# A change to a kernel

A Trainium2 kernel in Tile for eight cores. Each change is traced through the code before it is run; then its result is given, and at the end why.

## The inputs

From the reference program:

~~~python
D_MODEL = 1024
BATCH = 1
SEQ = 512
DEPTH = 1
CHUNK = 64
HEAD_DIM = 64
N_HEADS_SB = 8
N_HEADS_CA = 8
D_SB = N_HEADS_SB * HEAD_DIM
D_CA = N_HEADS_CA * HEAD_DIM
D_MIX = D_SB + D_CA
QUERY_BLOCK = 128
LEFT_CHUNKS = 8
BAND = (LEFT_CHUNKS + 1) * CHUNK
REL_CLIP = 128
N_GROUPS = 4
EXPERTS_PER_GROUP = 8
TOP_K = 2
D_EXPERT = 256
LN_EPS = 1e-5
DEEPNORM_ALPHA = (2.0 * DEPTH) ** 0.25
DEEPNORM_BETA = (8.0 * DEPTH) ** -0.25
kernel_name = "hybrid_stickbreak_chunkrel_hmoe_deepnorm"
_drawn_inputs = setup_float32
def setup_float32(seed: int = 0) -> dict:
    key = jax.random.key(0)
    ks = jax.random.split(key, 16)
    f32 = jnp.float32
    d = D_MODEL
    x = jax.random.normal(ks[0], (BATCH, SEQ, d), f32)
    w_in = jax.random.normal(ks[1], (DEPTH, d, 3 * D_SB + 3 * D_CA), f32) * d ** -0.5
    col_scale = jnp.concatenate([
        jnp.ones((2 * D_SB,), f32), jnp.full((D_SB,), DEEPNORM_BETA, f32),
        jnp.ones((2 * D_CA,), f32), jnp.full((D_CA,), DEEPNORM_BETA, f32)])
    w_in = w_in * col_scale
    w_out = jax.random.normal(ks[2], (DEPTH, D_MIX, d), f32) * D_MIX ** -0.5 * DEEPNORM_BETA
    rel_bias = jax.random.normal(ks[3], (DEPTH, N_HEADS_CA, 2 * REL_CLIP + 1), f32) * 0.1
    ln1_g = 1.0 + 0.01 * jax.random.normal(ks[4], (DEPTH, d), f32)
    ln1_b = 0.01 * jax.random.normal(ks[5], (DEPTH, d), f32)
    w_group = jax.random.normal(ks[6], (DEPTH, d, N_GROUPS), f32) * d ** -0.5
    b_group = 0.01 * jax.random.normal(ks[7], (DEPTH, N_GROUPS), f32)
    w_expert = jax.random.normal(ks[8], (DEPTH, N_GROUPS, d, EXPERTS_PER_GROUP), f32) * d ** -0.5
    b_expert = 0.01 * jax.random.normal(ks[9], (DEPTH, N_GROUPS, EXPERTS_PER_GROUP), f32)
    eshape = (DEPTH, N_GROUPS, EXPERTS_PER_GROUP)
    w_gate = jax.random.normal(ks[10], eshape + (d, D_EXPERT), f32) * d ** -0.5
    w_up = jax.random.normal(ks[11], eshape + (d, D_EXPERT), f32) * d ** -0.5 * DEEPNORM_BETA
    w_down = jax.random.normal(ks[12], eshape + (D_EXPERT, d), f32) * D_EXPERT ** -0.5 * DEEPNORM_BETA
    ln2_g = 1.0 + 0.01 * jax.random.normal(ks[13], (DEPTH, d), f32)
    ln2_b = 0.01 * jax.random.normal(ks[14], (DEPTH, d), f32)
    return {"x": x, "w_in": w_in, "w_out": w_out, "rel_bias": rel_bias,
            "ln1_g": ln1_g, "ln1_b": ln1_b, "w_group": w_group, "b_group": b_group,
            "w_expert": w_expert, "b_expert": b_expert, "w_gate": w_gate, "w_up": w_up,
            "w_down": w_down, "ln2_g": ln2_g, "ln2_b": ln2_b}
def setup_float32(seed=0):
    import zlib
    import numpy as np
    out = dict(_drawn_inputs(seed))
    spreads = {}
    factors = {'rel_bias': 8.0,
     'ln1_g': 4.53,
     'ln1_b': 4.153,
     'b_group': 8.0,
     'b_expert': 8.0,
     'ln2_g': 5.481,
     'ln2_b': 5.744}
    for name, (base, spread) in spreads.items():
        noise = np.random.default_rng([zlib.crc32(name.encode()), seed]).standard_normal(out[name].shape)
        drawn = base * np.exp(spread * noise) if base else spread * noise
        out[name] = __import__('jax').numpy.asarray(drawn.astype(out[name].dtype))
    for name, factor in factors.items():
        out[name] = (out[name] * factor).astype(out[name].dtype)
    return out
def setup_inputs():
    return {k: jnp.asarray(v).astype(jnp.bfloat16) for k, v in setup_float32(0).items()}
~~~

## The kernel

This version passes the check below. Parts that the changes do not touch are left out, as marked.

~~~python
import concourse.bass as bass
from concourse import mybir
from concourse.kernels.custom_comms.operand import get_peer_info
from concourse.libnrt import ArmIdentity
F32 = mybir.dt.float32
BF = mybir.dt.bfloat16
I32 = mybir.dt.int32
U32 = mybir.dt.uint32
ACT = mybir.ActivationFunctionType
ALU = mybir.AluOpType
ALPHA = 2.0 ** 0.25
EPS = 1e-5
GROUPS = [list(range(8))]
AX = ("core_a", "core_b", "hbm")
C = 64
def input_shard_spec():
    e = (None, ("core_a", "core_b"), "hbm", None, None)
    return {
        "w_gate": e,
        "w_up": e,
        "w_down": e,
        "rel_bias": (None, AX, None),
    }
def kernel(tc, ins, outs):
    nc = tc.nc
    out = outs[0]
    V, S, P, T = nc.vector, nc.scalar, nc.gpsimd, nc.tensor
    with tc.sbuf_pool(name="sb", bufs=1) as sb, tc.psum_pool(name="ps", bufs=7) as psp, tc.tile_pool(
        name="dr", bufs=1, space=bass.MemoryType.DRAM
    ) as dr:
        def bank(name, dtype=F32):
            n = 512 if dtype == F32 else 1024
            return psp.tile([128, n], dtype, name=name, tag="ps")
        S.preload_act_table_set("natural_log_exp_and_others")
        ones_b = sb.tile([128, 128], BF, name="ones_b")
        V.memset(ones_b[:], 1.0)
        fill = sb.tile([128, 512], BF, name="fill")
        V.memset(fill[:], 0.0)
        wm = psp.tile([128, 512], F32, name="wm", tag="wm", bufs=1)
        def warm(n, after=None, sync=False):
            i = None
            for _ in range(n):
                i = T.matmul(wm[:], lhsT=ones_b[:], rhs=fill[:], start=True, stop=True, skip_group_check=True)
                if after is not None:
                    tc.add_manual_dep(
                        i.ins, after.ins.name,
                        mybir.DependencyInfo(
                            mybir.DependencyClass.Sync if sync else mybir.DependencyClass.NoSync,
                            mybir.DependencyReason.DATA if sync else mybir.DependencyReason.DATA,
                        ),
                        reason="warm",
                    )
            return i
        rb = sb.tile([1, 640], BF, name="rb")
        S.dma_start(out=rb[:, 0:257], in_=ins["rel_bias"][0, :, :])
        def hold(i, after):
            tc.add_manual_dep(
                i.ins, after.ins.name, mybir.DependencyInfo(mybir.DependencyClass.Sync, mybir.DependencyReason.DATA), reason="hold"
            )
        x_sb = sb.tile([128, 4, 1024], BF, name="x_sb")
        for t in range(4):
            (nc.sync, S)[t % 2].dma_start(out=x_sb[:, t], in_=ins["x"][0, t * 128 : (t + 1) * 128, :])
        pid = nc.sync.partition_id()
        idb = sb.tile([128, 128], BF, name="idb")
        P.affine_select(out=idb[:], in_=ones_b[:], pattern=[[-1, 128]], compare_op=ALU.is_equal, fill=0.0, base=0, channel_multiplier=1)
        warm(4)
        P.tensor_copy(out=rb[:, 257:640], in_=rb[:, 256:257].to_broadcast([1, 383]))
        ext = dr.tile([1, 640], BF, name="ext")
        P.dma_start(out=ext[:], in_=rb[:])
        e_ap = ext[:]
        flip = sb.tile([128, 512], BF, name="flip")
        flipd = P.dma_start(out=flip[:], in_=bass.AP(tensor=e_ap.tensor, offset=e_ap.offset + 1, ap=[[1, 128], [1, 512]]))
        w_in = sb.tile([128, 8, 3, 2, 64], BF, name="w_in")
        w_in_v = ins["w_in"][0].rearrange("(k p) c -> p k c", p=128)
        for m in range(3):
            for s2 in range(2):
                nc.sync.dma_start(out=w_in[:, :, m, s2], in_=w_in_v[:, :, bass.ds(pid * 64 + (s2 * 3 + m) * 512, 64)])
        xres = sb.tile([128, 2, 256], BF, name="xres")
        for q in range(4):
# ... lines 80 to 83 left out
        w_out = sb.tile([128, 8, 1024], BF, name="w_out")
# ... lines 85 to 91 left out
        gb = {}
        for nm in ("ln1_g", "ln1_b", "ln2_g", "ln2_b"):
            gb[nm] = sb.tile([128, 256], BF, name=nm)
        wr_bf = sb.tile([128, 4, 4, 2, 8], BF, name="wr_bf")
        wgr_bf = sb.tile([128, 4, 2, 4], BF, name="wgr_bf")
        gcol = sb.tile([128, 2, 4, 2], BF, name="gcol")
        bcol = sb.tile([128, 8], BF, name="bcol")
        br_bf = sb.tile([64, 36], BF, name="br_bf")
        wg = sb.tile([128, 4, 8, 256], BF, name="wg")
        wu = sb.tile([128, 4, 8, 256], BF, name="wu")
        wd = sb.tile([128, 4, 2, 1024], BF, name="wd")
        def load_small():
            for q in range(4):
                nc.sync.dma_start(
                    out=wr_bf[:, q].rearrange("p g j e -> p g (j e)"),
                    in_=ins["w_expert"][0].rearrange("g (q p j) e -> q p g (j e)", q=4, p=128)[q],
                )
            nc.sync.dma_start(out=wgr_bf[:].rearrange("p h j g -> p h (j g)"), in_=ins["w_group"][0].rearrange("(h p j) g -> p h (j g)", h=4, p=128))
            for n, nm in enumerate(("ln1_g", "ln1_b")):
                nc.sync.dma_start(out=gcol[:, n], in_=ins[nm][0].rearrange("(h p j) -> p h j", h=4, p=128))
            nc.sync.dma_start(out=bcol[:], in_=ins["ln1_b"][0].rearrange("(k p) -> p k", p=128))
            nc.sync.dma_start(out=br_bf[:, 0:4], in_=ins["b_group"][0, :].partition_broadcast(64))
            nc.sync.dma_start(out=br_bf[:, 4:36], in_=ins["b_expert"][0].rearrange("g e -> (g e)").partition_broadcast(64))
            for nm in ("ln1_g", "ln1_b", "ln2_g", "ln2_b"):
                for q in range(4):
                    nc.sync.dma_start(out=gb[nm][q * 32 : (q + 1) * 32], in_=ins[nm][0, q * 256 : (q + 1) * 256].partition_broadcast(32))
        def load_experts(which, after=None):
            for w, e in which:
                src = {"g": "w_gate", "u": "w_up", "d": "w_down"}[w]
                dst = {"g": wg, "u": wu, "d": wd}[w]
                i = nc.sync.dma_start(out=dst[:, e], in_=ins[src][0, 0, e].rearrange("(k p) f -> p k f", p=128))
                if after is not None:
                    hold(i, after)
        load_small()
        load_experts([("g", 0), ("u", 0), ("g", 1), ("u", 1), ("g", 2)])
        ones_f = sb.tile([128, 128], F32, name="ones_f")
        P.memset(ones_f[:], 1.0)
        neg_b = sb.tile([128, 128], BF, name="neg_b")
        V.memset(neg_b[:], -1.0)
        idf = sb.tile([128, 128], F32, name="idf")
        P.affine_select(out=idf[:], in_=ones_f[:], pattern=[[-1, 128]], compare_op=ALU.is_equal, fill=0.0, base=0, channel_multiplier=1)
        mlt = sb.tile([128, 128], BF, name="mlt")
        P.affine_select(out=mlt[:], in_=ones_b[:], pattern=[[1, 128]], compare_op=ALU.is_gt, fill=0.0, base=0, channel_multiplier=-1)
        ntri = sb.tile([128, 128], BF, name="ntri")
        P.affine_select(out=ntri[:], in_=neg_b[:], pattern=[[-1, 128]], compare_op=ALU.is_gt, fill=0.0, base=0, channel_multiplier=1)
        pairc = sb.tile([128, 32], F32, name="pairc")
        V.reduce_sum(out=pairc[:], in_=idf[:].rearrange("p (q t) -> p t q", q=4), axis=mybir.AxisListType.X)
        pair = sb.tile([128, 4, 32], F32, name="pair")
# ... lines 140 to 142 left out
        iota8 = sb.tile([64, 8], F32, name="iota8")
        P.iota(iota8[:], pattern=[[1, 8]], base=0, channel_multiplier=0, allow_small_or_imprecise_dtypes=True)
        iota1 = sb.tile([128, C], BF, name="iota1")
        P.iota(iota1[:], pattern=[[1, C]], base=1, channel_multiplier=0, allow_small_or_imprecise_dtypes=True)
        strip = sb.tile([128, 512], BF, name="strip")
        def router_consts():
            wr = sb.tile([128, 4, 2, 36], F32, name="wr")
            wb = sb.tile([128, 4, 2, 36], F32, name="wb")
# ... lines 151 to 160 left out
            sums = sb.tile([128, 2, 36], F32, name="sums")
# ... lines 162 to 165 left out
            s10 = sb.tile([64, 2, 36], F32, name="s10")
            V.tensor_copy(out=s10[:, 0], in_=psum[0:64, 0:36])
            V.tensor_tensor(out=s10[:, 1], in0=psum[0:64, 36:72], in1=br_bf[:], op=ALU.add)
            bcf = sb.tile([128, 8], F32, name="bcf")
            V.tensor_copy(out=bcf[:], in_=bcol[:])
            return wr, s10, bcf
        qs = sb.tile([128, 512], BF, name="qs")
        qc = sb.tile([128, 512], BF, name="qc")
        P.memset(qs[64:128], 0.0)
        P.memset(qc[0:64], 0.0)
        anti = sb.tile([128, 128], BF, name="anti")
        P.affine_select(out=anti[:], in_=ones_b[:], pattern=[[1, 128]], compare_op=ALU.is_equal, fill=0.0, base=-127, channel_multiplier=1)
        epst = sb.tile([128, 1], F32, name="epst")
        V.memset(epst[:], EPS)
        negbig = sb.tile([128, 128], BF, name="negbig")
        bigc = sb.tile([128, 128], BF, name="bigc")
        V.memset(bigc[:], -1e30)
        P.affine_select(out=negbig[:], in_=bigc[:], pattern=[[-1, 128]], compare_op=ALU.is_ge, fill=0.0, base=0, channel_multiplier=1)
        xT = sb.tile([128, 8, 512], BF, name="xT")
        for t in range(4):
            pt = bank("pt", BF)
            for k in range(8):
                T.transpose(pt[:, k * 128 : (k + 1) * 128], x_sb[:, t, k * 128 : (k + 1) * 128], idb[:])
            src = pt[:].rearrange("p (k t) -> p k t", k=8)
            V.tensor_copy(out=xT[:, 0:4, t * 128 : (t + 1) * 128], in_=src[:, 0:4])
            S.copy(out=xT[:, 4:8, t * 128 : (t + 1) * 128], in_=src[:, 4:8])
        warm(4)
        kk = sb.tile([128, 512], BF, name="kk")
        pq, pk = bank("pq"), bank("pk")
        for k in range(8):
            T.matmul(pq[:], lhsT=w_in[:, k, 0], rhs=xT[:, k], start=k == 0, stop=k == 7)
        V.tensor_scalar(out=qs[0:64], in0=pq[0:64], scalar1=0.125, scalar2=None, op0=ALU.mult)
        S.mul(qc[64:128], pq[64:128], 0.125)
        for k in range(8):
            T.matmul(pk[:], lhsT=w_in[:, k, 1], rhs=xT[:, k], start=k == 0, stop=k == 7)
        V.tensor_copy(out=kk[:], in_=pk[:])
        vv = sb.tile([128, 4, 192], BF, name="vv")
        V.memset(vv[:, :, 64:128], 1.0)
        LEN = [512, 384, 256, 128]
        PIECES = [[(0, 0)], [(1, 0), (3, 384)], [(2, 0)]]
        WID = [512, 512, 256]
        where = {i: (b, o) for b, pc in enumerate(PIECES) for i, o in pc}
        kw = dict(stop=True, skip_group_check=True)
        yall = sb.tile([128, 8, 64], BF, name="yall")
        xall = sb.tile([128, 4, 1024], BF, name="xall")
        cwm = sb.tile([128, 4, 4], F32, name="cwm")
        recv = sb.tile([128, 2, 8, 256], BF, name="recv")
        oall = sb.tile([128, 2, 8, 256], BF, name="oall")
        with tc.collective(
            replica_groups=GROUPS, shared_outs=[yall[:], xall[:], cwm[:], recv[:], oall[:]], sems=8
        ) as cc:
# ... lines 217 to 224 left out
            ez = [sb.tile([128, 512], F32, name=f"ez{b}") for b in range(3)]
            sp = [sb.tile([128, 512], F32, name=f"sp{b}") for b in range(3)]
            spb = [sb.tile([128, 512], BF, name=f"spb{b}") for b in range(3)]
            for b in range(3):
                w = WID[b]
                S.activation(out=ez[b][:, 0:w], in_=z[b][:, 0:w], func=ACT.Exp)
                V.tensor_scalar(out=ez[b][:, 0:w], in0=ez[b][:, 0:w], scalar1=2.0**60, scalar2=None, op0=ALU.min)
            for b in range(3):
                w = WID[b]
                S.activation(out=ez[b][:, 0:w], in_=ez[b][:, 0:w], func=ACT.Ln, bias=1.0)
                V.tensor_tensor(out=sp[b][:, 0:w], in0=z[b][:, 0:w], in1=ez[b][:, 0:w], op=ALU.max)
                for i, o in PIECES[b]:
                    L = LEN[i]
                    lastspb = P.affine_select(
                        out=spb[b][:, o : o + L], in_=sp[b][:, o : o + L], pattern=[[1, L]], compare_op=ALU.is_gt,
                        fill=0.0, base=0, channel_multiplier=-1,
                    )
            pv = bank("pv")
            for i in range(4):
                for k in range(8):
                    T.matmul(
                        pv[:, i * 128 : (i + 1) * 128], lhsT=xT[:, k, i * 128 : (i + 1) * 128], rhs=w_in[:, k, 2],
                        start=k == 0, stop=k == 7,
                    )
            pv_v = pv[:].rearrange("p (i c) -> p i c", i=4)
            V.tensor_copy(out=vv[:, :, 0:64], in_=pv_v[:, :, 0:64])
            S.copy(out=vv[:, :, 128:192], in_=pv_v[:, :, 64:128])
            pstrip = bank("pstrip")
            T.matmul(pstrip[:], lhsT=anti[:], rhs=flip[:], start=True, stop=True)
            S.copy(out=strip[:], in_=pstrip[:])
            P.memset(strip[64:128, 0:64], -1e30)
            negm = sb.tile([128, 4], BF, name="negm")
            mx = sb.tile([128, 4], F32, name="mx")
            for j in (3, 2, 1, 0):
                a = bank(f"a{j}")
                n = 128 * (j + 1)
                T.matmul(a[:, 0:n], lhsT=qc[:, j * 128 : (j + 1) * 128], rhs=kk[:, 0:n], start=True, **kw)
                for i in range(j + 1):
                    T.matmul(
                        a[:, i * 128 : (i + 1) * 128], lhsT=strip[:, (j - i) * 128 : (j - i + 1) * 128], rhs=idb[:],
                        start=False, **kw,
                    )
                V.reduce_max(out=mx[:, j : j + 1], in_=a[:, 0:n], axis=mybir.AxisListType.X)
            V.tensor_scalar(out=negm[:], in0=mx[:], scalar1=-1.0, scalar2=None, op0=ALU.mult)
            for b in range(3):
                for i, o in PIECES[b]:
                    T.matmul(z[b][:, o : o + 128], lhsT=idb[:], rhs=negbig[:], start=False, **kw)
                    for j in range(i, 4):
# ... lines 273 to 278 left out
            wt = [sb.tile([128, 512], BF, name=f"wt{b}") for b in range(3)]
# ... lines 280 to 284 left out
            pexp = [sb.tile([128, 512], BF, name=f"pe{b}") for b in range(3)]
            for b, pc in enumerate(PIECES):
                for n, (i, o) in enumerate(pc):
                    L = LEN[i]
# ... lines 289 to 299 left out
            yT = sb.tile([128, 512], BF, name="yT")
# ... lines 301 to 306 left out
            rs = sb.tile([128, 512], F32, name="rs")
            S.activation(out=rs[64:128], in_=pc_[0:64], func=ACT.Ln)
            S.activation(out=rs[64:128], in_=rs[64:128], func=ACT.Exp, scale=-1.0)
            V.tensor_tensor(out=yT[64:128], in0=pc_[64:128], in1=rs[64:128], op=ALU.mult)
            py = bank("py")
            for i in range(4):
                b, o = where[i]
                last = T.matmul(
                    py[0:64, i * 128 : 512], lhsT=vv[:, i, 0:64], rhs=wt[b][:, o : o + LEN[i]], start=i == 0, **kw
                )
            warm(8, last)
            V.tensor_copy(out=yT[0:64], in_=py[0:64])
            n = cc.remote_dma_broadcast_einops(
                yall[:], yT[:].rearrange("p (s f) -> p s f", s=8), remote_sem=sems[0], rearrange="R P S F -> S P R F"
            )
            cc.wait_inc(sems[0], n, acquire=[yall[:]])
            with tc.issue_after(lastspb.ins), tc.issue_after(lastsub.ins):
                wr, s10, bcf = router_consts()
            pm = bank("pm")
            for k in range(8):
                for u in range(2):
                    for q in range(4):
                        first = T.matmul(
                            pm[q * 32 : (q + 1) * 32, u * 256 : (u + 1) * 256], lhsT=yall[:, k, u * 32 : (u + 1) * 32],
                            rhs=w_out[:, k, q * 256 : (q + 1) * 256], start=k == 0 and u == 0, **kw, tile_position=(0, q * 32),
                        )
                        if k == 0 and u == 0 and q == 0:
                            load_experts([("u", 2), ("g", 3), ("u", 3)], after=first)
            def moments(pre, zz, mom, u):
                junk = sb.tile([128, 256], F32, name=f"{pre}jk{u}")
                S.activation(out=junk[:], in_=zz, func=ACT.Square, accum_out=mom[:, 2 * u + 1 : 2 * u + 2])
            def inv_std(pre, ms, n):
                v = ms[:].rearrange("p (n k) -> p n k", k=2)
                sq = sb.tile([ms.shape[0], n], F32, name=pre + "sq")
                V.tensor_tensor(out=sq[:], in0=v[:, :, 0], in1=v[:, :, 0], op=ALU.mult)
                nv = sb.tile([ms.shape[0], n], F32, name=pre + "nv")
                V.tensor_tensor(out=nv[:], in0=sq[:], in1=v[:, :, 1], op=ALU.subtract)
                rstd = sb.tile([ms.shape[0], n], F32, name=pre + "rs")
                S.activation(out=rstd[:], in_=nv[:], func=ACT.Ln, scale=-1.0, bias=epst[0 : ms.shape[0]])
                S.activation(out=rstd[:], in_=rstd[:], func=ACT.Exp, scale=-0.5)
                return rstd
            pair_l = pair[:].rearrange("p q t -> p (q t)")
            z1 = sb.tile([128, 2, 256], F32, name="z1")
            mom1 = sb.tile([128, 4], F32, name="mom1")
            ptr = bank("ptr")
            zT = sb.tile([128, 2, 2, 128], F32, name="zT")
            for u in range(2):
                V.scalar_tensor_tensor(
                    out=z1[:, u], in0=xres[:, u], scalar=ALPHA, in1=pm[:, u * 256 : (u + 1) * 256], op0=ALU.mult, op1=ALU.add,
                    accum_out=mom1[:, 2 * u : 2 * u + 1],
                )
                moments("l1", z1[:, u], mom1, u)
                for j in range(2):
                    T.transpose(ptr[:, (u * 2 + j) * 128 : (u * 2 + j + 1) * 128], z1[:, u, bass.ds(j, 128, 2)], idf[:])
            S.copy(out=zT[:, 0].rearrange("p j t -> p (j t)"), in_=ptr[:, 0:256])
            V.tensor_copy(out=zT[:, 1].rearrange("p j t -> p (j t)"), in_=ptr[:, 256:512])
            pst1 = bank("pst1")
            T.matmul(pst1[:, 0:4], lhsT=pair_l, rhs=mom1[:], start=True, **kw)
            for r in range(4):
                T.matmul(
                    pst1[r * 32 : (r + 1) * 32, 4:6], lhsT=pair[:, 0], rhs=mom1[:, (r % 2) * 2 : (r % 2) * 2 + 2], start=False, **kw,
                    tile_position=(0, r * 32),
                )
            ms = sb.tile([128, 6], F32, name="ms")
            V.tensor_copy(out=ms[:], in_=pst1[:, 0:6])
            rstd = inv_std("l1", ms, 3)
            pl = bank("pl")
            for q in range(4):
                for j in range(2):
                    for u in range(2):
                        lastl = T.matmul(
                            pl[u * 32 : (u + 1) * 32, 0:36], lhsT=zT[:, u, j, q * 32 : (q + 1) * 32], rhs=wr[:, q, j],
                            start=q == 0 and j == 0, **kw, tile_position=(0, u * 32),
                        )
            xg = sb.tile([128, 2, 256], F32, name="xg")
            x1b = sb.tile([128, 2, 256], BF, name="x1b")
            for u in range(2):
                V.scalar_tensor_tensor(
                    out=xg[:, u], in0=z1[:, u], scalar=ms[:, 2 * u : 2 * u + 1], in1=gb["ln1_g"][:], op0=ALU.subtract, op1=ALU.mult
                )
            for u in range(2):
                S.activation(out=x1b[:, u], in_=xg[:, u], func=ACT.Copy, scale=rstd[:, u : u + 1])
            ns = []
            for u in range(2):
# ... lines 391 to 396 left out
                ))
            warm(20, lastl)
            nmu = sb.tile([64, 1], F32, name="nmu")
            V.tensor_scalar(out=nmu[:], in0=ms[0:64, 4:5], scalar1=-1.0, scalar2=None, op0=ALU.mult)
            lgt = sb.tile([64, 36], F32, name="lgt")
            V.scalar_tensor_tensor(out=lgt[:], in0=s10[:, 0], scalar=nmu[:], in1=pl[0:64, 0:36], op0=ALU.mult, op1=ALU.add)
            lg = sb.tile([64, 36], F32, name="lg")
            V.scalar_tensor_tensor(out=lg[:], in0=lgt[:], scalar=rstd[0:64, 2:3], in1=s10[:, 1], op0=ALU.mult, op1=ALU.add)
            gm = sb.tile([64, 1], F32, name="gm")
            V.reduce_max(out=gm[:], in_=lg[:, 0:4], axis=mybir.AxisListType.X)
            selm = sb.tile([64, 4, 8], F32, name="selm")
            V.scalar_tensor_tensor(
                out=selm[:], in0=lg[:, 0:4].unsqueeze(2).to_broadcast([64, 4, 8]), scalar=gm[:],
                in1=lg[:, 4:36].rearrange("p (g e) -> p g e", g=4), op0=ALU.is_ge, op1=ALU.mult,
            )
            sel = sb.tile([64, 8], F32, name="sel")
            V.reduce_sum(out=sel[:], in_=selm[:].rearrange("p g e -> p e g"), axis=mybir.AxisListType.X)
            em8 = sb.tile([64, 8], F32, name="em8")
            V.max(out=em8[:], in_=sel[:])
            nm = sb.tile([64, 2], F32, name="nm")
            V.tensor_scalar(out=nm[:, 0:1], in0=em8[:, 0:1], scalar1=-1.0, scalar2=None, op0=ALU.mult)
            V.tensor_scalar(out=nm[:, 1:2], in0=gm[:], scalar1=-1.0, scalar2=None, op0=ALU.mult)
            ee = sb.tile([64, 8], F32, name="ee")
            eei = S.activation(out=ee[:], in_=sel[:], func=ACT.Exp, bias=nm[:, 0:1])
            eg = sb.tile([64, 4], F32, name="eg")
            gs = sb.tile([64, 1], F32, name="gs")
            e2i = S.activation(out=eg[:], in_=lg[:, 0:4], func=ACT.Exp, bias=nm[:, 1:2], accum_out=gs[:])
            with tc.issue_after(e2i.ins), tc.issue_after(eei.ins):
                S.preload_act_table(ACT.Silu)
            w2 = sb.tile([64, 8], F32, name="w2")
            sw = sb.tile([64, 1], F32, name="sw")
            V.scalar_tensor_tensor(
                out=w2[:], in0=sel[:], scalar=em8[:, 1:2], in1=ee[:], op0=ALU.is_ge, op1=ALU.mult, accum_out=sw[:]
            )
            den = sb.tile([64, 1], F32, name="den")
            V.tensor_tensor(out=den[:], in0=sw[:], in1=gs[:], op=ALU.mult)
            c1 = sb.tile([64, 1], F32, name="c1")
            V.reciprocal(out=c1[:], in_=den[:])
            gc = sb.tile([64, 4], F32, name="gc")
            V.tensor_scalar(out=gc[:], in0=lg[:, 0:4], scalar1=gm[:], scalar2=c1[:], op0=ALU.is_ge, op1=ALU.mult)
            cw = sb.tile([64, 4, 8], F32, name="cw")
            cwi = V.tensor_tensor(
                out=cw[:], in0=gc[:].unsqueeze(2).to_broadcast([64, 4, 8]),
                in1=w2[:].unsqueeze(1).to_broadcast([64, 4, 8]), op=ALU.mult,
            )
            x1 = sb.tile([128, 2, 256], F32, name="x1")
            with tc.issue_after(cwi.ins):
                for u in range(2):
                    V.scalar_tensor_tensor(
                        out=x1[:, u], in0=xg[:, u], scalar=rstd[:, u : u + 1], in1=gb["ln1_b"][:], op0=ALU.mult, op1=ALU.add
                    )
            n = cc.remote_dma_broadcast_einops(
                cwm[:], cw[:].rearrange("p g e -> p (g e)"), remote_sem=sems[3],
                rearrange="R (b a) (S e) -> S (R a) b e", sizes={"a": 16, "e": 4},
            )
            cc.wait_inc(sems[3], n, acquire=[cwm[:]])
            for u in range(2):
                cc.wait_inc(sems[1 + u], ns[u], acquire=[xall[:, 2 * u : 2 * u + 2]])
            mask = sb.tile([128, 4, 4], BF, name="mask")
            V.tensor_scalar(out=mask[:], in0=cwm[:], scalar1=0.0, scalar2=None, op0=ALU.is_gt)
            cwb = sb.tile([128, 4, 4], BF, name="cwb")
            V.tensor_copy(out=cwb[:], in_=cwm[:])
            pp = bank("pp")
            T.matmul(pp[:, 0:16], lhsT=mlt[:], rhs=mask[:].rearrange("p b e -> p (b e)"), start=True, **kw)
            for b in range(3):
                T.matmul(
                    pp[:, (b + 1) * 4 : 16], lhsT=ones_b[:], rhs=mask[:, b : b + 1, :].to_broadcast([128, 3 - b, 4]),
                    start=False, **kw,
                )
            pos = sb.tile([128, 4, 4], BF, name="pos")
# ... lines 467 to 470 left out
            sel_t = sb.tile([128, 4, 4, C], BF, name="sel_t")
            for b in range(4):
                V.tensor_tensor(
                    out=sel_t[:, b], in0=iota1[:].unsqueeze(1).to_broadcast([128, 4, C]),
                    in1=pos[:, b].unsqueeze(2).to_broadcast([128, 4, C]), op=ALU.is_equal,
                )
            xe = sb.tile([128, 8, 4 * C], BF, name="xe")
            for d2 in range(4):
                px = bank("px")
                for dd in range(2):
                    d = d2 * 2 + dd
                    for b in range(4):
                        first = T.matmul(
                            px[:, dd * 256 : (dd + 1) * 256], lhsT=xall[:, b, d * 128 : (d + 1) * 128],
                            rhs=sel_t[:, b].rearrange("p e c -> p (e c)"), start=b == 0, stop=b == 3,
                        )
                        if d == 0 and b == 0:
                            load_experts([("d", 0), ("d", 1), ("d", 2), ("d", 3)], after=first)
                for dd in range(2):
                    d = d2 * 2 + dd
                    if dd == 0:
                        V.tensor_scalar(
                            out=xe[:, d], in0=px[:, dd * 256 : (dd + 1) * 256], scalar1=bcf[:, d : d + 1], scalar2=None, op0=ALU.add
                        )
                    else:
                        S.activation(out=xe[:, d], in_=px[:, dd * 256 : (dd + 1) * 256], func=ACT.Identity, bias=bcf[:, d : d + 1])
            hid = sb.tile([128, 2, 4, C], BF, name="hid")
            osb = sb.tile([128, 2, 1024], BF, name="osb")
            for q in range(2):
# ... lines 500 to 509 left out
                if q == 0:
# ... lines 511 to 517 left out
                    ws = sb.tile([128, 2], F32, name="ws")
# ... lines 519 to 522 left out
                    selT = sb.tile([128, 2, 4, 128], BF, name="selT")
# ... lines 524 to 531 left out
                sg = sb.tile([128, 2, 2, C], F32, name=f"sg{q}")
# ... lines 533 to 551 left out
            ysb = sb.tile([128, 4, 1024], BF, name="ysb")
            nr = []
            for u in range(2):
                nu = 0
                for h in range(2):
                    for b in (2 * u, 2 * u + 1):
# ... lines 558 to 563 left out
                        else:
                            lastc = S.copy(out=dst, in_=py2[:])
                    for q in (2 * h, 2 * h + 1):
                        nu += cc.remote_dma_broadcast_einops(
                            recv[q * 32 : (q + 1) * 32, u], ysb[:, 2 * u : 2 * u + 2, q * 256 : (q + 1) * 256],
                            remote_sem=sems[4 + u], rearrange="R (S a) c f -> S (c a) R f", sizes={"a": 16},
                        )
                nr.append(nu)
            warm(6, lasty)
            with tc.issue_after(lastc.ins):
                S.preload_act_table_set("natural_log_exp_and_others")
            for u in range(2):
                cc.wait_inc(sems[4 + u], nr[u], acquire=[recv[:, u]])
            z2 = sb.tile([128, 2, 256], F32, name="z2")
            ob = sb.tile([128, 2, 256], BF, name="ob")
            for u in range(2):
                pr = bank("pr")
                for r in range(8):
                    T.matmul(pr[:, 0:256], lhsT=idb[:], rhs=recv[:, u, r], start=r == 0, stop=r == 7)
                mom = sb.tile([128, 2], F32, name=f"mom2{u}")
                V.scalar_tensor_tensor(
                    out=z2[:, u], in0=x1[:, u], scalar=ALPHA, in1=pr[:, 0:256], op0=ALU.mult, op1=ALU.add, accum_out=mom[:, 0:1]
                )
                moments(f"l2{u}", z2[:, u], mom, 0)
                pst2 = bank("pst2")
                T.matmul(pst2[:, 0:2], lhsT=pair_l, rhs=mom[:], start=True, stop=True)
                m2 = sb.tile([128, 2], F32, name=f"m2{u}")
                V.tensor_copy(out=m2[:], in_=pst2[:, 0:2])
                r2 = inv_std(f"l2{u}", m2, 1)
                V.scalar_tensor_tensor(
                    out=z2[:, u], in0=z2[:, u], scalar=m2[:, 0:1], in1=gb["ln2_g"][:], op0=ALU.subtract, op1=ALU.mult
                )
                V.scalar_tensor_tensor(out=ob[:, u], in0=z2[:, u], scalar=r2[:], in1=gb["ln2_b"][:], op0=ALU.mult, op1=ALU.add)
            engines = [mybir.EngineType.Pool, mybir.EngineType.SP, mybir.EngineType.Activation]
            for arm in tc.SwitchCoreId(engines, n=256):
# ... lines 599 to 616 left out
~~~

## The check

Each version is built for the chip and then run in the instruction-level simulator with its race detector on. The run must end, and the outputs must be finite and agree with the reference within bounds. A version can fail by a data race, a semaphore race, a deadlock, NaN or inf, wrong values, a read of memory that it has not written, or a refusal by the build. The simulator fills memory that was never written with NaN and refuses most reads of bytes that still belong to an earlier tile. Tile gives a tile its slot at its first write; tiles of one tag take their slots in the order in which the code first writes them, while other ready work may be reordered; a deadlock over slots is found when the kernel is built.

## Change 1, to the kernel above

~~~diff
--- before.py
+++ after.py
@@ -63,7 +63,7 @@
         pid = nc.sync.partition_id()
         idb = sb.tile([128, 128], BF, name="idb")
         P.affine_select(out=idb[:], in_=ones_b[:], pattern=[[-1, 128]], compare_op=ALU.is_equal, fill=0.0, base=0, channel_multiplier=1)
-        warm(4)
+        warm(5)
         P.tensor_copy(out=rb[:, 257:640], in_=rb[:, 256:257].to_broadcast([1, 383]))
         ext = dr.tile([1, 640], BF, name="ext")
         P.dma_start(out=ext[:], in_=rb[:])
@@ -112,9 +112,6 @@
             nc.sync.dma_start(out=bcol[:], in_=ins["ln1_b"][0].rearrange("(k p) -> p k", p=128))
             nc.sync.dma_start(out=br_bf[:, 0:4], in_=ins["b_group"][0, :].partition_broadcast(64))
             nc.sync.dma_start(out=br_bf[:, 4:36], in_=ins["b_expert"][0].rearrange("g e -> (g e)").partition_broadcast(64))
-            for nm in ("ln1_g", "ln1_b", "ln2_g", "ln2_b"):
-                for q in range(4):
-                    nc.sync.dma_start(out=gb[nm][q * 32 : (q + 1) * 32], in_=ins[nm][0, q * 256 : (q + 1) * 256].partition_broadcast(32))
         def load_experts(which, after=None):
             for w, e in which:
                 src = {"g": "w_gate", "u": "w_up", "d": "w_down"}[w]
@@ -123,7 +120,10 @@
                 if after is not None:
                     hold(i, after)
         load_small()
-        load_experts([("g", 0), ("u", 0), ("g", 1), ("u", 1), ("g", 2)])
+        load_experts([("g", 0), ("u", 0), ("g", 1)])
+        for nm in ("ln1_g", "ln1_b", "ln2_g", "ln2_b"):
+            for q in range(4):
+                nc.sync.dma_start(out=gb[nm][q * 32 : (q + 1) * 32], in_=ins[nm][0, q * 256 : (q + 1) * 256].partition_broadcast(32))
         ones_f = sb.tile([128, 128], F32, name="ones_f")
         P.memset(ones_f[:], 1.0)
         neg_b = sb.tile([128, 128], BF, name="neg_b")
@@ -189,7 +189,6 @@
             src = pt[:].rearrange("p (k t) -> p k t", k=8)
             V.tensor_copy(out=xT[:, 0:4, t * 128 : (t + 1) * 128], in_=src[:, 0:4])
             S.copy(out=xT[:, 4:8, t * 128 : (t + 1) * 128], in_=src[:, 4:8])
-        warm(4)
         kk = sb.tile([128, 512], BF, name="kk")
         pq, pk = bank("pq"), bank("pk")
         for k in range(8):
@@ -198,7 +197,12 @@
         S.mul(qc[64:128], pq[64:128], 0.125)
         for k in range(8):
             T.matmul(pk[:], lhsT=w_in[:, k, 1], rhs=xT[:, k], start=k == 0, stop=k == 7)
-        V.tensor_copy(out=kk[:], in_=pk[:])
+        V.tensor_copy(out=kk[:, 0:256], in_=pk[:, 0:256])
+        S.copy(out=kk[:, 256:512], in_=pk[:, 256:512])
+        pstrip = bank("pstrip")
+        T.matmul(pstrip[:], lhsT=anti[:], rhs=flip[:], start=True, stop=True)
+        S.copy(out=strip[:], in_=pstrip[:])
+        P.memset(strip[64:128, 0:64], -1e30)
         vv = sb.tile([128, 4, 192], BF, name="vv")
         V.memset(vv[:, :, 64:128], 1.0)
         LEN = [512, 384, 256, 128]
@@ -239,20 +243,6 @@
                         out=spb[b][:, o : o + L], in_=sp[b][:, o : o + L], pattern=[[1, L]], compare_op=ALU.is_gt,
                         fill=0.0, base=0, channel_multiplier=-1,
                     )
-            pv = bank("pv")
-            for i in range(4):
-                for k in range(8):
-                    T.matmul(
-                        pv[:, i * 128 : (i + 1) * 128], lhsT=xT[:, k, i * 128 : (i + 1) * 128], rhs=w_in[:, k, 2],
-                        start=k == 0, stop=k == 7,
-                    )
-            pv_v = pv[:].rearrange("p (i c) -> p i c", i=4)
-            V.tensor_copy(out=vv[:, :, 0:64], in_=pv_v[:, :, 0:64])
-            S.copy(out=vv[:, :, 128:192], in_=pv_v[:, :, 64:128])
-            pstrip = bank("pstrip")
-            T.matmul(pstrip[:], lhsT=anti[:], rhs=flip[:], start=True, stop=True)
-            S.copy(out=strip[:], in_=pstrip[:])
-            P.memset(strip[64:128, 0:64], -1e30)
             negm = sb.tile([128, 4], BF, name="negm")
             mx = sb.tile([128, 4], F32, name="mx")
             for j in (3, 2, 1, 0):
@@ -266,6 +256,16 @@
                     )
                 V.reduce_max(out=mx[:, j : j + 1], in_=a[:, 0:n], axis=mybir.AxisListType.X)
             V.tensor_scalar(out=negm[:], in0=mx[:], scalar1=-1.0, scalar2=None, op0=ALU.mult)
+            pv = bank("pv")
+            for i in range(4):
+                for k in range(8):
+                    T.matmul(
+                        pv[:, i * 128 : (i + 1) * 128], lhsT=xT[:, k, i * 128 : (i + 1) * 128], rhs=w_in[:, k, 2],
+                        start=k == 0, stop=k == 7,
+                    )
+            pv_v = pv[:].rearrange("p (i c) -> p i c", i=4)
+            S.copy(out=vv[:, :, 128:192], in_=pv_v[:, :, 64:128])
+            V.tensor_copy(out=vv[:, :, 0:64], in_=pv_v[:, :, 0:64])
             for b in range(3):
                 for i, o in PIECES[b]:
                     T.matmul(z[b][:, o : o + 128], lhsT=idb[:], rhs=negbig[:], start=False, **kw)
@@ -314,8 +314,9 @@
                 last = T.matmul(
                     py[0:64, i * 128 : 512], lhsT=vv[:, i, 0:64], rhs=wt[b][:, o : o + LEN[i]], start=i == 0, **kw
                 )
-            warm(8, last)
-            V.tensor_copy(out=yT[0:64], in_=py[0:64])
+            V.tensor_copy(out=yT[0:64, 0:256], in_=py[0:64, 0:256])
+            S.copy(out=yT[0:64, 256:512], in_=py[0:64, 256:512])
+            warm(14, last)
             n = cc.remote_dma_broadcast_einops(
                 yall[:], yT[:].rearrange("p (s f) -> p s f", s=8), remote_sem=sems[0], rearrange="R P S F -> S P R F"
             )
@@ -331,20 +332,20 @@
                             rhs=w_out[:, k, q * 256 : (q + 1) * 256], start=k == 0 and u == 0, **kw, tile_position=(0, q * 32),
                         )
                         if k == 0 and u == 0 and q == 0:
-                            load_experts([("u", 2), ("g", 3), ("u", 3)], after=first)
+                            load_experts([("u", 1), ("g", 2), ("u", 2)], after=first)
             def moments(pre, zz, mom, u):
                 junk = sb.tile([128, 256], F32, name=f"{pre}jk{u}")
                 S.activation(out=junk[:], in_=zz, func=ACT.Square, accum_out=mom[:, 2 * u + 1 : 2 * u + 2])
-            def inv_std(pre, ms, n):
-                v = ms[:].rearrange("p (n k) -> p n k", k=2)
-                sq = sb.tile([ms.shape[0], n], F32, name=pre + "sq")
-                V.tensor_tensor(out=sq[:], in0=v[:, :, 0], in1=v[:, :, 0], op=ALU.mult)
-                nv = sb.tile([ms.shape[0], n], F32, name=pre + "nv")
-                V.tensor_tensor(out=nv[:], in0=sq[:], in1=v[:, :, 1], op=ALU.subtract)
-                rstd = sb.tile([ms.shape[0], n], F32, name=pre + "rs")
-                S.activation(out=rstd[:], in_=nv[:], func=ACT.Ln, scale=-1.0, bias=epst[0 : ms.shape[0]])
-                S.activation(out=rstd[:], in_=rstd[:], func=ACT.Exp, scale=-0.5)
-                return rstd
+            def inv_std(pre, pst, n):
+                ms = sb.tile([128, n, 2], F32, name=pre + "ms")
+                V.tensor_copy(out=ms[:].rearrange("p n k -> p (n k)"), in_=pst)
+                sq = sb.tile([128, n], F32, name=pre + "sq")
+                V.tensor_tensor(out=sq[:], in0=ms[:, :, 0], in1=ms[:, :, 0], op=ALU.mult)
+                var = sb.tile([128, n], F32, name=pre + "var")
+                V.tensor_tensor(out=var[:], in0=ms[:, :, 1], in1=sq[:], op=ALU.subtract)
+                rstd = sb.tile([128, n], F32, name=pre + "rs")
+                P.tensor_scalar(out=rstd[:], in0=var[:], scalar1=EPS, scalar2=-0.5, op0=ALU.add, op1=ALU.pow)
+                return ms, rstd
             pair_l = pair[:].rearrange("p q t -> p (q t)")
             z1 = sb.tile([128, 2, 256], F32, name="z1")
             mom1 = sb.tile([128, 4], F32, name="mom1")
@@ -358,8 +359,7 @@
                 moments("l1", z1[:, u], mom1, u)
                 for j in range(2):
                     T.transpose(ptr[:, (u * 2 + j) * 128 : (u * 2 + j + 1) * 128], z1[:, u, bass.ds(j, 128, 2)], idf[:])
-            S.copy(out=zT[:, 0].rearrange("p j t -> p (j t)"), in_=ptr[:, 0:256])
-            V.tensor_copy(out=zT[:, 1].rearrange("p j t -> p (j t)"), in_=ptr[:, 256:512])
+            S.copy(out=zT[:].rearrange("p u j t -> p (u j t)"), in_=ptr[:])
             pst1 = bank("pst1")
             T.matmul(pst1[:, 0:4], lhsT=pair_l, rhs=mom1[:], start=True, **kw)
             for r in range(4):
@@ -367,9 +367,7 @@
                     pst1[r * 32 : (r + 1) * 32, 4:6], lhsT=pair[:, 0], rhs=mom1[:, (r % 2) * 2 : (r % 2) * 2 + 2], start=False, **kw,
                     tile_position=(0, r * 32),
                 )
-            ms = sb.tile([128, 6], F32, name="ms")
-            V.tensor_copy(out=ms[:], in_=pst1[:, 0:6])
-            rstd = inv_std("l1", ms, 3)
+            ms, rstd = inv_std("l1", pst1[:, 0:6], 3)
             pl = bank("pl")
             for q in range(4):
                 for j in range(2):
@@ -382,7 +380,7 @@
             x1b = sb.tile([128, 2, 256], BF, name="x1b")
             for u in range(2):
                 V.scalar_tensor_tensor(
-                    out=xg[:, u], in0=z1[:, u], scalar=ms[:, 2 * u : 2 * u + 1], in1=gb["ln1_g"][:], op0=ALU.subtract, op1=ALU.mult
+                    out=xg[:, u], in0=z1[:, u], scalar=ms[:, u, 0:1], in1=gb["ln1_g"][:], op0=ALU.subtract, op1=ALU.mult
                 )
             for u in range(2):
                 S.activation(out=x1b[:, u], in_=xg[:, u], func=ACT.Copy, scale=rstd[:, u : u + 1])
@@ -397,7 +395,7 @@
                 ))
             warm(20, lastl)
             nmu = sb.tile([64, 1], F32, name="nmu")
-            V.tensor_scalar(out=nmu[:], in0=ms[0:64, 4:5], scalar1=-1.0, scalar2=None, op0=ALU.mult)
+            V.tensor_scalar(out=nmu[:], in0=ms[0:64, 2, 0:1], scalar1=-1.0, scalar2=None, op0=ALU.mult)
             lgt = sb.tile([64, 36], F32, name="lgt")
             V.scalar_tensor_tensor(out=lgt[:], in0=s10[:, 0], scalar=nmu[:], in1=pl[0:64, 0:36], op0=ALU.mult, op1=ALU.add)
             lg = sb.tile([64, 36], F32, name="lg")
@@ -430,15 +428,15 @@
             )
             den = sb.tile([64, 1], F32, name="den")
             V.tensor_tensor(out=den[:], in0=sw[:], in1=gs[:], op=ALU.mult)
+            cu = sb.tile([64, 4, 8], F32, name="cu")
+            V.scalar_tensor_tensor(
+                out=cu[:], in0=lg[:, 0:4].unsqueeze(2).to_broadcast([64, 4, 8]), scalar=gm[:],
+                in1=w2[:].unsqueeze(1).to_broadcast([64, 4, 8]), op0=ALU.is_ge, op1=ALU.mult,
+            )
             c1 = sb.tile([64, 1], F32, name="c1")
             V.reciprocal(out=c1[:], in_=den[:])
-            gc = sb.tile([64, 4], F32, name="gc")
-            V.tensor_scalar(out=gc[:], in0=lg[:, 0:4], scalar1=gm[:], scalar2=c1[:], op0=ALU.is_ge, op1=ALU.mult)
             cw = sb.tile([64, 4, 8], F32, name="cw")
-            cwi = V.tensor_tensor(
-                out=cw[:], in0=gc[:].unsqueeze(2).to_broadcast([64, 4, 8]),
-                in1=w2[:].unsqueeze(1).to_broadcast([64, 4, 8]), op=ALU.mult,
-            )
+            cwi = V.tensor_scalar(out=cw[:], in0=cu[:], scalar1=c1[:], scalar2=None, op0=ALU.mult)
             x1 = sb.tile([128, 2, 256], F32, name="x1")
             with tc.issue_after(cwi.ins):
                 for u in range(2):
@@ -453,7 +451,8 @@
             for u in range(2):
                 cc.wait_inc(sems[1 + u], ns[u], acquire=[xall[:, 2 * u : 2 * u + 2]])
             mask = sb.tile([128, 4, 4], BF, name="mask")
-            V.tensor_scalar(out=mask[:], in0=cwm[:], scalar1=0.0, scalar2=None, op0=ALU.is_gt)
+            mi = V.tensor_scalar(out=mask[:], in0=cwm[:], scalar1=0.0, scalar2=None, op0=ALU.is_gt)
+            load_experts([("g", 3), ("u", 3), ("d", 0), ("d", 1), ("d", 2), ("d", 3)], after=mi)
             cwb = sb.tile([128, 4, 4], BF, name="cwb")
             V.tensor_copy(out=cwb[:], in_=cwm[:])
             pp = bank("pp")
@@ -480,12 +479,10 @@
                 for dd in range(2):
                     d = d2 * 2 + dd
                     for b in range(4):
-                        first = T.matmul(
+                        T.matmul(
                             px[:, dd * 256 : (dd + 1) * 256], lhsT=xall[:, b, d * 128 : (d + 1) * 128],
                             rhs=sel_t[:, b].rearrange("p e c -> p (e c)"), start=b == 0, stop=b == 3,
                         )
-                        if d == 0 and b == 0:
-                            load_experts([("d", 0), ("d", 1), ("d", 2), ("d", 3)], after=first)
                 for dd in range(2):
                     d = d2 * 2 + dd
                     if dd == 0:
@@ -569,9 +566,7 @@
                             remote_sem=sems[4 + u], rearrange="R (S a) c f -> S (c a) R f", sizes={"a": 16},
                         )
                 nr.append(nu)
-            warm(6, lasty)
-            with tc.issue_after(lastc.ins):
-                S.preload_act_table_set("natural_log_exp_and_others")
+            warm(1, lasty)
             for u in range(2):
                 cc.wait_inc(sems[4 + u], nr[u], acquire=[recv[:, u]])
             z2 = sb.tile([128, 2, 256], F32, name="z2")
@@ -587,11 +582,9 @@
                 moments(f"l2{u}", z2[:, u], mom, 0)
                 pst2 = bank("pst2")
                 T.matmul(pst2[:, 0:2], lhsT=pair_l, rhs=mom[:], start=True, stop=True)
-                m2 = sb.tile([128, 2], F32, name=f"m2{u}")
-                V.tensor_copy(out=m2[:], in_=pst2[:, 0:2])
-                r2 = inv_std(f"l2{u}", m2, 1)
+                m2, r2 = inv_std(f"l2{u}", pst2[:, 0:2], 1)
                 V.scalar_tensor_tensor(
-                    out=z2[:, u], in0=z2[:, u], scalar=m2[:, 0:1], in1=gb["ln2_g"][:], op0=ALU.subtract, op1=ALU.mult
+                    out=z2[:, u], in0=z2[:, u], scalar=m2[:, 0, 0:1], in1=gb["ln2_g"][:], op0=ALU.subtract, op1=ALU.mult
                 )
                 V.scalar_tensor_tensor(out=ob[:, u], in0=z2[:, u], scalar=r2[:], in1=gb["ln2_b"][:], op0=ALU.mult, op1=ALU.add)
             engines = [mybir.EngineType.Pool, mybir.EngineType.SP, mybir.EngineType.Activation]
~~~

### Trace

1. The diff, in order.
 - Warm-ups on `wm`: 4 to 5, then 4 to 0, 8 to 14, 6 to 1.
 - `gb` loads move from `load_small` to after three expert loads; expert loads regroup to 3, 3 and 6, the last held on `mi`.
 - `kk` and `yT[0:64]` evacuations split between `V` and `S`.
 - `pstrip` and `strip` move before the collective; `pv` and `vv` move after the `a` loop (tag `ps`).
 - `inv_std` returns a `[128, n, 2]` tile plus `rstd`, with `pow` on `P`.
 - `zT` is copied by `S` alone; `cu` replaces `gc`; the second `natural_log_exp` preload goes.

2. Warm-ups. `warm` writes only `wm`, with `start=True`, from `ones_b` and `fill`, both memset earlier. `wm` has its own tag and one bank, and no printed line reads it. `last` is assigned in the `py` loop before `warm(14, last)`. `lasty` is still passed from left-out lines that the diff does not touch. The dependency is between matmuls on one engine, pointing backward, so no cycle arises.

3. Does any expert slice get lost or loaded twice? First group: g0, u0, g1. After `first` of `pm`: u1, g2, u2. After `mi`: g3, u3, d0, d1, d2, d3. That is 3+3+6=12, each of three weights times four experts once. Tile orders each consumer after its load because it tracks the tiles `wg`, `wu`, `wd`.

4. Could the load held on `mi` stall the SP queue so that `mi` never comes? `mi` reads `cwm`, which needs every core's broadcast of `cw`. `cw` needs `w2`, `c1`, `lg`, `ms` and the `wr_bf` loads, all written earlier in the code and none reading a slice of the last group. Each core therefore sends `cw` without the held loads. `mi` is a real vector instruction, and `hold` uses `after.ins.name`. The cycle does not exist.

5. `gb` loads. The tiles are created above `load_small`; the loop has the same 4 by 4 transfers to partitions `q*32:(q+1)*32`, so all 128 partitions are filled. First reader is `in1=gb["ln1_g"][:]`, much later. The loop names `nm` and `q` now bind in the kernel body, and `nm` is rebound to a tile before its uses as one.

6. Split copies. `kk[:, 0:256]` and `kk[:, 256:512]` cover 512 columns; `yT[0:64]` likewise covers 0:256 and 256:512, and `yT[64:128]` is filled by the softmax half. Do `V` and `S` collide, as both read one PSUM bank? The Trainium skill's PSUM page says that two engines on one bank and quadrant collide, even read with read. Tile serializes any same-bank pair of two engines within a tensor, so the split reads take turns.

7. `pstrip`. Operands: `anti` is selected above, `flip` is loaded by DMA near the start, and `strip` exists. The `S.copy` then `P.memset(strip[64:128, 0:64])` keeps its order by the overlap on `strip`. The first reader is the `a` matmul with `strip[:, (j-i)*128...]`, later. `flip` comes from `ext`, from `rb`, none of which waits on TensorE.

8. Slots of `ps`: seven banks, plus `wm` makes eight. Early first writes: four `pt`, `pq`, `pk`, `pstrip`, seven in all. The z tiles are created in left-out lines; taking three, they reuse released `pt` banks. Then `a3`, `a2`, `a1`, `a0`: 3+4=7. `pv` needs one more, so it waits for `a3` to be released. In printed lines the last reader of each `a` is `reduce_max`, which needs only that bank's matmuls; `a3` frees without `pv`. `vv` is consumed only by later attention matmuls, such as `py`. No wait on `pv` precedes the release of `a3`. Lines 273 to 299 are partly left out, but the change leaves them alone and the number of banks live there does not grow from `pv`, which frees after its two copies.

9. `vv` columns: 0:64 from `V`, 64:128 memset to 1.0, 128:192 from `S`: 192 filled. `pv` still uses `start=k == 0` per complete group, so each clearing of bits finds earlier column groups finished.

10. `inv_std`. For `n=3`, `ms` takes six columns: `ms[:, u, 0:1]` is column 2u, and `ms[0:64, 2, 0:1]` is column 4, matching the old indices. Columns 4:6 of `pst1` are written on four 32-partition groups, so all 128 rows exist. For `n=1`, `pst2[:, 0:2]` gives mean and square moment. Sign: before, `nv = mean² - E2` went through `scale=-1.0`; now `var = E2 - mean²`, the same. `(var+EPS)^-0.5` equals `exp(-0.5 ln(var+EPS))`.

11. Is the Pool instruction legal? `P.tensor_scalar` reads `var` and writes `rstd`, both F32 SBUF; the PSUM operand is taken by `V.tensor_copy`. The Trainium skill's GPSIMD page forbids PSUM there, which this meets. It does not say whether `pow` is accepted on that engine; that stays a residual risk. NaN would need `var < -1e-5`, unlikely for a residual of order one. Its neighbours on Pool that are written before it have no dependence on its readers, and each wait for `rstd` is generated by Tile. `epst` stays written but unread.

12. Names: `l1ms`, `l20ms`, `l21ms` differ, as do `sq`, `var` and `rs` variants. `ms` is a local in `inv_std`, rebound by the caller as `ms, rstd`. The second `u` makes its own `m2`.

13. `zT` is `[128,2,2,128]`, 512 columns, in `(u j t)` order; the four transposes write `(u*2+j)*128`, the same order.

14. `cu = (lg >= gm) * w2`, `[64,4,8]`; `cw = cu * c1` equals the old product up to rounding. `c1` is `[64,1]`. `cwi` is still a vector instruction for `issue_after`.

15. The removed preload leaves `Square` in `moments` after Silu. The ScalarE page states that a compiler pass puts a table load before any activation that needs one. `lastc` merely goes unused. `router_consts` is partly left out, but its call site and tags are unchanged.

16. Weighing: no missing writer, cycle or lost column appears. The riskiest new access is `P.tensor_scalar(... op1=ALU.pow)`, SBUF to SBUF, fed by `V.tensor_copy(... in_=pst)`. The moved `pv` slot closes on `reduce_max` of `a3`. The forecast is a pass, with refusal of the Pool `pow` as the main alternative.

Verdict before the run: it passes the check (chance of passing: 82 in 100).

### Result

The version was refused by the build.

~~~text
AssertionError: tensor_scalar on nc.gpsimd: op0=add and op1=pow must each be one of bypass, add, subtract, mult, max, min, is_equal, is_gt, is_ge, is_le, is_lt, the Pool engine's TENSOR_SCALAR op set (neuron-cc: NCC_IXCG966 "Instruction engine check failed (Pool)"; a bit-vector op pair is a Vector-engine-only form there, NCC_IBIR766). not_equal and the bit-vector ops run on nc.vector.tensor_scalar; divide, pow, mod and abs_max on neither engine's tensor_scalar
~~~

## Trying a fix

Step 11 left open whether Pool accepts `pow`; the message settles it. In `inv_std`, `P.tensor_scalar(... op0=ALU.add, op1=ALU.pow)` has an allowed `op0`, but `pow` is outside the Pool set. The build stops at the first call, `inv_std("l1", pst1[:, 0:6], 3)`; both `l2` calls share the line. The message also rules `pow` out for `nc.vector.tensor_scalar`, so another engine letter is no cure. A repair must supply `(var + EPS) ** -0.5` by accepted instructions. ScalarE's `Ln` with bias `epst`, then `Exp` with scale -0.5, gives it and keeps the new `var` sign and returned pair. The removed `natural_log_exp_and_others` preload rested on `pow`: after Silu, the `l2` calls again need `Ln` and `Exp`, so it returns.

~~~diff
--- before.py
+++ after.py
@@ -345,5 +345,6 @@
                 V.tensor_tensor(out=var[:], in0=ms[:, :, 1], in1=sq[:], op=ALU.subtract)
                 rstd = sb.tile([128, n], F32, name=pre + "rs")
-                P.tensor_scalar(out=rstd[:], in0=var[:], scalar1=EPS, scalar2=-0.5, op0=ALU.add, op1=ALU.pow)
+                S.activation(out=rstd[:], in_=var[:], func=ACT.Ln, bias=epst[:])
+                S.activation(out=rstd[:], in_=rstd[:], func=ACT.Exp, scale=-0.5)
                 return ms, rstd
             pair_l = pair[:].rearrange("p q t -> p (q t)")
@@ -568,4 +569,6 @@
                 nr.append(nu)
             warm(1, lasty)
+            with tc.issue_after(lastc.ins):
+                S.preload_act_table_set("natural_log_exp_and_others")
             for u in range(2):
                 cc.wait_inc(sems[4 + u], nr[u], acquire=[recv[:, u]])
~~~

No `pow` remains in printed lines. `var` is positive as E2 minus squared mean, so `Ln` takes scale 1 with `epst`, a `[128, 1]` tile matching all 128 rows. No tile or PSUM bank is added, and the preload stands where the passing version had it. What remains is a second fault hidden by the refusal: the moved `pv` slot, the expert loads held on `mi`, or a left-out reader of `gc` or the old `ms` shape. None shows, so a pass is likely. Chance of passing: 88 in 100.

The patched version passed the check.

The pass confirms that the build accepts `Ln` with bias `epst` followed by `Exp` on `S`, and that the moved `pv`, the held expert loads and the split copies run clean with it; it was not run on a chip. The patch cures the fault for the check. It gives up the single Pool instruction and the preload's removal. No run tested the preload alone, so "`Exp`, so it returns" is not proven necessary. No other printed place uses `pow`.

## Why change 1 failed

The rule comes from the message: each op of a `tensor_scalar` must be in the op set of the engine that it is given to, whatever the shapes and the memory of its operands. Before the change these lines were safe because `inv_std` took the power as `Ln` and `Exp` activations on `S` and gave `tensor_scalar` no such op.

On a chip. The build refuses this version, so no program exists and nothing reaches a chip.

The trace in hindsight. Step 11 went wrong. It tested only the memory side of the Pool instruction, `var` and `rstd` in SBUF with no PSUM operand, and left the op as "a residual risk". Step 16 then forecast a pass with "refusal of the Pool `pow` as the main alternative". So the right line was named and the wrong side chosen.

The printed code held a warning: the passing kernel builds this quantity from `Ln` and `Exp` on `S`, and no printed `tensor_scalar` of it uses `pow`. That is a hint, not proof; the list itself stands only in the message.

Step 8 takes three z banks from left-out lines, so its slot count is only partly supported; the patched version keeps that placement and passes. Step 15 weighs the removed preload with `Square` alone left after Silu; with `Ln` and `Exp` back in `inv_std` that premise no longer holds, and the patched version restores the preload.

To carry over. When a change moves arithmetic into a `tensor_scalar`, check each of `op0` and `op1` against the op set of the engine it is given to, as well as the operands' memory. By the message `pow` is allowed in the `tensor_scalar` of neither Pool nor VectorE, while `Ln` and `Exp` activations on ScalarE build and give this power within the bounds of the check.
